# A change to a kernel

A Trainium2 kernel in raw Bass. Each change is traced through the code before it is run; then its result is given, and at the end why.

## The inputs

From the reference program:

~~~python
D_MODEL = 1024
BATCH = 1
SEQ = 256
DEPTH = 2
HEAD_DIM = 64
HEADS_PER_MIXER = 4
N_MIXERS = 4
N_HEADS = N_MIXERS * HEADS_PER_MIXER
MIX_WIDTH = N_HEADS * HEAD_DIM
QKV_WIDTH = 3 * HEADS_PER_MIXER * HEAD_DIM
Q_BLOCK = 128
IDX_HEADS = 8
IDX_DIM = 64
DSA_TOPK = 256
DILATED_PAIRS = ((128, 1), (512, 4), (2048, 16))
MOBA_BLOCK = 256
MOBA_TOPK = 3
N_ALIBI_MIXERS = 3
N_ALIBI_HEADS = N_ALIBI_MIXERS * HEADS_PER_MIXER
ALIBI_MAX_EXP = 8.0
N_IN = N_MIXERS * QKV_WIDTH + IDX_HEADS * IDX_DIM + IDX_DIM + IDX_HEADS
D_FF = 2816
N_EXPERTS = 8
TOP_K_EXPERTS = 2
D_FF_EXPERT = 3584
EXPERT_BLOCK = 128
NORM_EPS = 1e-6
ADA_INIT_SCALE = 0.5
kernel_name = "hybrid_sb_dsa_dilated_moba_moe_block"
_drawn_inputs = setup_inputs
def setup_inputs(seed: int = 0) -> dict:
    key = jax.random.key(seed)
    ks = jax.random.split(key, 17)
    n_dense = (DEPTH + 1) // 2
    n_moe = DEPTH // 2
    f32 = jnp.float32
    def nrm(k, shape, fan_in):
        return jax.random.normal(k, shape, f32) * fan_in ** -0.5
    def gain(k, shape):
        return 1.0 + 0.02 * jax.random.normal(k, shape, f32)
    return {
        'x': jax.random.normal(ks[0], (BATCH, SEQ, D_MODEL), f32),
        'c': jax.random.normal(ks[1], (BATCH, D_MODEL), f32),
        'w_ada': nrm(ks[2], (DEPTH, D_MODEL, 6 * D_MODEL), D_MODEL) * ADA_INIT_SCALE,
        'b_ada': 0.02 * jax.random.normal(ks[3], (DEPTH, 6 * D_MODEL), f32),
        'g_mix': gain(ks[4], (DEPTH, D_MODEL)),
        'w_in': nrm(ks[5], (DEPTH, D_MODEL, N_IN), D_MODEL),
        'g_heads': gain(ks[6], (DEPTH, N_HEADS, HEAD_DIM)),
        'w_out': nrm(ks[7], (DEPTH, MIX_WIDTH, D_MODEL), MIX_WIDTH),
        'g_ffn': gain(ks[8], (DEPTH, D_MODEL)),
        'w_ff_gate': nrm(ks[9], (n_dense, D_MODEL, D_FF), D_MODEL),
        'w_ff_up': nrm(ks[10], (n_dense, D_MODEL, D_FF), D_MODEL),
        'w_ff_down': nrm(ks[11], (n_dense, D_FF, D_MODEL), D_FF),
        'w_router': nrm(ks[12], (n_moe, D_MODEL, N_EXPERTS), D_MODEL),
        'w_exp_gate': nrm(ks[13], (n_moe, N_EXPERTS, D_MODEL, D_FF_EXPERT), D_MODEL),
        'w_exp_up': nrm(ks[14], (n_moe, N_EXPERTS, D_MODEL, D_FF_EXPERT), D_MODEL),
        'w_exp_down': nrm(ks[15], (n_moe, N_EXPERTS, D_FF_EXPERT, D_MODEL), D_FF_EXPERT),
        'g_final': gain(ks[16], (D_MODEL,)),
    }
def setup_inputs(seed=0):
    import zlib
    import numpy as np
    out = dict(_drawn_inputs(seed))
    spreads = {}
    factors = {'g_heads': 3.708, 'g_ffn': 3.318, 'g_final': 2.875}
    for name, (base, spread) in spreads.items():
        noise = np.random.default_rng([zlib.crc32(name.encode()), seed]).standard_normal(out[name].shape)
        drawn = base * np.exp(spread * noise) if base else spread * noise
        out[name] = jnp.asarray(drawn.astype(out[name].dtype))
    for name, factor in factors.items():
        out[name] = (out[name] * factor).astype(out[name].dtype)
    return out
~~~

## The kernel

This version passes the check below. Parts that the changes do not touch are left out, as marked.

~~~python
from contextlib import ExitStack
import numpy as np
import concourse.bass as bass
from concourse import mybir
F32 = mybir.dt.float32
I32 = mybir.dt.int32
U32 = mybir.dt.uint32
ALU = mybir.AluOpType
ACT = mybir.ActivationFunctionType
AX_X = mybir.AxisListType.X
P = 128
T = 256
D = 1024
KC = D // P
DEPTH = 2
HD = 64
NH = 4
MIX = 4
QKV = 3 * NH * HD
IH = 8
DSA_K = T // 4
FF = 2816
NE = 8
FE = 3584
EPS = 1e-6
CW = 512
HC = CW // 2
SLOTS = 7
FJ = -(-FF // CW)
ES = 4
EW = FE // ES
EH = EW // 2
ET = EW // P
KP = KC // 2
BIG = 1e30
ARENA = 8800
TAKEN = -3e38
SQ = P + T
ALIBI = 12
C_IDENT, C_ONES = 0, P
C_FOLD = 2 * P
C_FIRST = C_FOLD + 32
C_TRIU, C_NEGTRI, C_NEGONES, C_SLOT = (C_FIRST + i * P for i in range(4))
C_STICK = C_SLOT + T
C_CAUSAL = C_STICK + SQ
C_IOTA = C_CAUSAL + SQ
C_END = C_IOTA + NE
ADA = 6 * D // CW
GATES = (4, 5, 10, 11)
STICK, SPARSE, DILATED, LOCAL = range(MIX)
SEQ = (STICK, DILATED, LOCAL, SPARSE)
SLOPE_NO = {SPARSE: 0, DILATED: 1, LOCAL: 2}
TOPK_STEPS = DSA_K // 8
# ... lines 54 to 56 left out
    def add(*steps):
        out.extend(steps)
    def proj(*g):
        add(*(("proj", x) for x in g))
    def ada_sum(whole=True):
        i = next(late, None)
        if i is not None:
            add(("sum", i))
            if whole:
                rest()
    def rest():
        add(*[("rest", i) for what, i in out if what == "sum" and ("rest", i) not in out])
    def ada():
        add(*[("ada", i) for what, i in out if what == "sum" and ("ada", i) not in out])
    def head(n, lo, hi):
        if lo <= n < hi:
            add(("score", n))
        if lo <= n - 2 < hi:
            add(("turn", n - 2))
        if lo <= n - 3 < hi:
            add(("pv", n - 3))
            if (n - 3) % NH == NH - 1:
                add(("out", 1 + (n - 3) // NH))
# ... lines 80 to 145 left out
def group_key(l, g):
    if g < 5:
        return ("idxq" if g < 4 else "idxkw", l, 0)
    s, t = divmod(g - 5, 5)
    return ("qk" if t < 4 else "v", l, SEQ[s])
def stream():
    out = [("ada", 0, i) for i in range(4)]
    for l in range(DEPTH):
        for what, n in PLANS[l]:
            key = {"proj": lambda: group_key(l, n), "sum": lambda: ("ada", l, n)}.get(what, lambda: None)()
            if key and key not in out:
                out.append(key)
        out += [("wout", l, 0), ("wout", l, 1)]
# ... lines 159 to 166 left out
PLANS = [plan(l) for l in range(DEPTH)]
STREAM = stream()
BASE = len(STREAM)
SHIFT = -BASE % SLOTS
PLACE = {key: ((i + SHIFT) % SLOTS, (i + SHIFT) // SLOTS) for i, key in enumerate(STREAM)}
FIRST_USE = {s: min(u for a, u in PLACE.values() if a == s) for s in range(SLOTS)}
EARLY = 4
LAST_HEADS = SEQ[-1]
HEADS_ORDER = [m for m in range(MIX) if m != LAST_HEADS] + [LAST_HEADS]
TURNS = (0, 1, 7, 2, 6, 3, 5, 4)
def ada_after(l, at):
    i = STREAM.index(at) + 1
    out = []
    while i < len(STREAM) and STREAM[i][0] == "ada":
        out.append(STREAM[i])
        i += 1
    return out
ADA_ORDER = [k for k in STREAM if k[0] == "ada"]
ADA_NO = {k: n for n, k in enumerate(ADA_ORDER)}
CAPS = (64, 96, 160)
UNITS = {1: [("half", 0)], 2: [("half", 0), ("quarter", 64)], 3: [("wide", 0), ("quarter", 128)],
         4: [("wide", 0), ("wide", 128)]}
TURNED_AT = (0, 2, 4, 3, 5, 7, 8)
ITEMS = {n: sum(2 if kind == "wide" else 1 for kind, _ in units) for n, units in UNITS.items()}
def constants():
    p = np.arange(P)[:, None]
    j = np.arange(P)[None, :]
# ... lines 194 to 216 left out
def build(nc, x, c, w_ada, b_ada, g_mix, w_in, g_heads, w_out, g_ffn, w_ff_gate, w_ff_up, w_ff_down,
          w_router, w_exp_gate, w_exp_up, w_exp_down, g_final, ctab_in, btab_in, out):
    with ExitStack() as ctx:
        def sb(name, shape, dt=F32):
            return ctx.enter_context(nc.sbuf_tensor(name, shape, dt))
        def sem(name):
            return ctx.enter_context(nc.semaphore(name))
# ... lines 224 to 243 left out
        def part(n):
            At.at += n
            assert At.at <= ARENA
            return arena[:, At.at - n:At.at]
# ... lines 248 to 271 left out
        ys = part(2 * D).rearrange("p (q n) -> p q n", q=2)
# ... lines 273 to 275 left out
        selgT = part(2 * T).rearrange("p (q n) -> p q n", q=2)
# ... lines 277 to 301 left out
        TAIL = 2 * KC * EW + ET * D
# ... lines 303 to 307 left out
        def expert_of(eng, r, last=NE - 1):
            return eng.value_load(route_i[0:1, 0, bass.ds(r, 1)], min_val=0, max_val=last)
        def start_of(eng, e):
            return eng.value_load(route_i[0:1, 2, bass.ds(e, 1)], min_val=0, max_val=2 * T)
        def class_of(eng, r):
            return eng.value_load(route_i[0:1, 1, bass.ds(r, 1)], min_val=1, max_val=4)
        gfin = bt[:, 0:3, :].rearrange("p a n -> p (a n)")[:, 0:D]
        bank = [ctx.enter_context(nc.psum_tensor(f"bank{i}", [P, CW], F32)) for i in range(8)]
# ... lines 316 to 340 left out
        full_g = [sem(f"gate_in{i}") for i in range(KP)]
        full_u = [sem(f"up_in{i}") for i in range(KP)]
        full_d = [sem(f"down_in{i}") for i in range(3)]
        g_used, u_used, d_used = sem("gate_pieces_used"), sem("up_pieces_used"), sem("down_pieces_used")
        eg_p, eu_p, esg_a, eh_v = sem("expert_gate"), sem("expert_up"), sem("expert_silu"), sem("expert_hidden")
        et_p, et_a, ey_p = sem("expert_hidden_t"), sem("expert_hidden_t_copied"), sem("expert_out")
        selg_v, sgt_p, sgt_a = sem("scatter_weights"), sem("scatter_transposed"), sem("scatter_matrix")
        ys_a, ys_v, sct_p = sem("expert_out_copied_a"), sem("expert_out_copied_v"), sem("scattered")
        yzero_v, yacc_v = sem("banks_cleared"), sem("y_summed")
# ... lines 350 to 354 left out
        def slot(key, n):
            return ring[:, PLACE[key][0], 0:KC * n].rearrange("p (c n) -> p c n", c=KC)
        def slot_rows(key, nr):
            return ring[:, PLACE[key][0], 0:nr * D].rearrange("p (c n) -> p c n", c=nr)
        def arrived(eng, key):
            s, u = PLACE[key]
            eng.wait_ge(full[s], 16 * (u - FIRST_USE[s] + 1))
        def released(key):
            kind, l, i = key
            turn = SEQ.index(i) if kind in ("qk", "v") else 0
            return {"ada": (ada_p, ADA_NO.get(key, 0) + 1), "idxq": (proj_p, 25 * l + 4), "idxkw": (proj_p, 25 * l + 5),
                    "qk": (proj_p, 25 * l + 9 + 5 * turn), "v": (proj_p, 25 * l + 10 + 5 * turn),
                    "wout": (wo_p, 4 * l + 3 + i), "ffg": (gu_p, min(4 * i + 4, FF // P)),
                    "ffu": (gu_p, min(4 * i + 4, FF // P)), "ffd": (y_p, i + 1 + 3 * (i == FJ - 1))}[kind]
        def released_by(lo, hi):
            return [released(key) for key in STREAM[-SLOTS:] if PLACE[key][0] * KC * CW < hi
                    and (PLACE[key][0] + 1) * KC * CW > lo]
        def done(n, i):
            return i + 1 if i < ITEMS[n] - 1 else 4
        def share(n, i):
            return 1 if i < ITEMS[n] - 1 else 5 - ITEMS[n]
        def before_last(n, i):
            return 1 if i < ITEMS[n] - 2 else 5 - ITEMS[n]
        def turn_bank(no, ch):
            if no % 3 == 1 and ch == 2 * LAST_HEADS + 1:
                return bank[0]
            return bank[4 + ch // 2] if no % 3 == 1 or no == 0 else bank[(0, 1, 4, 6)[ch // 2]]
        def roots_of(lo, hi):
            return st[:, 8:40].rearrange("p (b a) -> p b a", b=2)[:, :, lo:hi]
        def norm_no(l, which):
            return 3 * l + which
        def ff_tiles(j):
            return (min(FF, (j + 1) * CW) - j * CW) // P
# ... lines 388 to 411 left out
            def gate_bias(l, kind):
                a = (3 * kind + 2) * D
                sp.dma_start(gates[:, kind, :], b_ada[l:l + 1, a:a + D].to_broadcast([P, D])).then_inc(s_gbias, 16)
            later = [0, 1]
            def load(key):
                s, u = PLACE[key]
                n = STREAM.index(key)
                if n >= SLOTS:
                    old = STREAM[n - SLOTS]
                    sp.wait_ge(*released(old))
                    if later == [0, 1] and old[0] == "ffg" or later == [1] and old[:2] == ("idxq", 1):
                        kind = later.pop(0)
                        sp.wait_ge(x_v, 4 * kind + 4)
                        gate_bias(1, kind)
                src, dst = source(key)
                sp.dma_start(dst, src).then_inc(full[s], 16)
# ... lines 428 to 446 left out
            def room(J, lo, hi, used, n):
                if J == 0:
                    for s, n in released_by(lo, hi):
                        sp.wait_ge(s, n)
                else:
                    sp.wait_ge(used, n)
# ... lines 453 to 460 left out
                def rows_of(w, lo, n, a, b):
                    return w[0, bass.ds(e, 1), lo:lo + n, a:b].rearrange("e r n -> (e r) n")
# ... lines 463 to 484 left out
        def _(pe):
            mm = nc.tensor.matmul
            def ada_rows(i):
                key = ("ada", 0, i)
                if i >= 2:
                    pe.wait_ge(row_c, i - 1)
                arrived(pe, key)
                for k in range(KC):
                    g = k % 4
                    last = mm(bank[i % 2][32 * g:32 * g + 32, :], cond[:, k:k + 1].to_broadcast([P, 32]),
                              slot(key, CW)[:, k, :], start=(k < 4), stop=(k >= 4))
                last.then_inc(row_p, 1)
            def ada_early(i):
                pe.wait_ge(row_c, i + 1)
                if i:
                    pe.wait_ge(ada_c, i)
                for t in range(4):
                    last = mm(bank[2][:, t:t + 1], early[i % 2][:, t * P:(t + 1) * P], fold[:, 0:1], start=True, stop=True)
                last.then_inc(ada_p, 1)
            def ada(key):
                n = ADA_NO[key]
                pe.wait_ge(ada_c, n)
                pe.wait_ge(acc_r, n + 1 - EARLY)
                if key[2] in GATES:
                    last = mm(bank[2][:, :], ones, acc[:, :], start=True, stop=True)
                else:
                    for q in range(4):
                        last = mm(bank[2][32 * q:32 * q + 32, 0:4], fold,
                                  folded.rearrange("p (t q) -> p q t", q=4)[:, q, :], start=True, stop=True)
                last.then_inc(ada_p, 1)
# ... lines 515 to 532 left out
            def turned(no):
                pe.wait_ge(tr_v, 4 * (no + 1) - (no + 2) // 3)
                pe.wait_ge(tr_a, 4 * (no + 1) + (no + 2) // 3)
            def group(G):
                if G >= 2:
                    pe.wait_ge(proj_c, G - 1)
                return bank[G % 2]
# ... lines 540 to 552 left out
            for l in range(DEPTH):
# ... lines 554 to 556 left out
                def project(g):
# ... lines 558 to 580 left out
                    last.then_inc(proj_p, 1)
                def half(h):
                    return slice(HD * (h % 2), HD * (h % 2) + HD)
                def values(s):
                    return vAB[:, s] if s < 2 else vCD[:, s - 2]
                def index_weights():
                    pe.wait_ge(proj_c, 25 * l + 5)
                    out_bank(0)
                    for b in range(2):
                        last = mm(bank[3][:, b * IH:(b + 1) * IH], iwT[:, b * P:(b + 1) * P], fold[:, 32 - IH:32],
                                  start=True, stop=True)
                    last.then_inc(iw_p, 1)
                def index_scores(h):
                    if h == 0:
                        pe.wait_ge(proj_c, 25 * l + 5)
                    if h >= 4:
                        pe.wait_ge(is_a, IH * l + h - 3)
                    o = bank[4 + h % 4]
                    mm(o[:, 0:P], iq[half(h), h // 2, 0:P], ik[half(h), 0:P], start=True, stop=True)
                    mm(o[:, P:SQ], iq[half(h), h // 2, P:T], ik[half(h), :], start=True, stop=True).then_inc(is_p, 1)
                def stick_scores(h):
                    pe.wait_ge(is_a, IH * l + 5 + h)
                    pe.wait_ge(proj_c, 25 * l + 9)
                    q, k = qkT[half(h), 0, h // 2, :], qkT[half(h), 0, 2 + h // 2, :]
                    mm(bank[4 + h][:, 0:T], k[:, 0:P], q, start=True, stop=True)
                    mm(bank[4 + h][:, T:SQ], k[:, P:T], q[:, P:T], start=True, stop=True).then_inc(z_p, 1)
                def stick_sums(h):
                    if h == 0 and l == 0:
                        pe.wait_ge(s_const2, 16)
                    pe.wait_ge(sp_r, NH * l + h + 1)
                    o = bank[4 + h]
                    mm(o[:, 0:T], ct[:, C_NEGTRI:C_NEGTRI + P], eb[:, h, 0:T], start=True, stop=True)
                    mm(o[:, P:T], ct[:, C_NEGONES:C_NEGONES + P], eb[:, h, T:SQ], start=False, stop=True,
                       skip_group_check=True)
                    mm(o[:, T:SQ], ct[:, C_NEGTRI:C_NEGTRI + P], eb[:, h, T:SQ], start=True, stop=True).then_inc(suf_p, 1)
                def pv(m, h, wt, o):
                    v = values(m)
                    mm(o[:, h * HD:(h + 1) * HD], wt[:, 0:P], v[:, 0, h * HD:(h + 1) * HD], start=True, stop=True)
                    dst = o[:, T + h * HD:T + (h + 1) * HD]
                    mm(dst, wt[:, P:T], v[:, 0, h * HD:(h + 1) * HD], start=True, stop=False)
                    return mm(dst, wt[:, T:SQ], v[:, 1, h * HD:(h + 1) * HD], start=False, stop=True)
                def out_bank(m):
                    if 4 * l + m:
                        pe.wait_ge(o_v, 4 * l + m)
                def stick_out():
                    pe.wait_ge(proj_c, 25 * l + 10)
                    for h in range(NH):
                        pe.wait_ge(stA_a, NH * l + h + 1)
                        if h == 0:
                            out_bank(0)
                        last = pv(0, h, zb[:, h, :], bank[3])
                    last.then_inc(o_p, 1)
# ... lines 633 to 647 left out
                def turn_weights(n):
                    N = ALIBI * l + n
                    pe.wait_ge(e_a, N + 1)
                    if n >= 2:
                        pe.wait_ge(pt_c, N - 1)
                    for t in range(3):
                        last = nc.tensor.transpose(bank[6 + n % 2][:, t * P:(t + 1) * P],
                                                   ex[:, n % 2, t * P:(t + 1) * P], ident)
                    last.then_inc(pt_p, 1)
                def apply(n):
                    m, h = 1 + n // NH, n % NH
                    pe.wait_ge(pt_c, ALIBI * l + n + 1)
                    if h == 0:
                        pe.wait_ge(proj_c, 25 * l + 10 + 5 * m)
                        out_bank(m)
                    pv(m, h, pt[:, n % 2, :], bank[3]).then_inc(o_p, 1)
# ... lines 664 to 698 left out
                if l == 0:
                    n = 0
                    summed = []
                    for j in range(FJ + 1):
# ... lines 703 to 721 left out
                        if j:
# ... lines 723 to 726 left out
                            for b in range(2):
                                for hf in range(2):
                                    for r in range(ff_tiles(j - 1)):
                                        last = mm(bank[4 + 2 * hf + b][:, :], ffT[:, (j - 1) % 2, r, b * P:(b + 1) * P],
                                                  w[:, r, hf * CW:(hf + 1) * CW], start=(j == 1 and r == 0),
                                                  stop=(j == FJ and r == ff_tiles(j - 1) - 1))
                                    if j == FJ or (b, hf) == (1, 1):
                                        last.then_inc(y_p, 1)
            pe.wait_ge(wr_v, 1)
# ... lines 736 to 752 left out
                for k in range(KC):
                    for b in range(2):
                        last = mm(bank[4 * h + k // 2][:, k % 2 * T:(k % 2 + 1) * T], xn[:, b, k * P:(k + 1) * P],
                                  sel[:, b, h * T:(h + 1) * T], start=(b == 0), stop=(b == 1))
                    if k % 2:
                        last.then_inc(gat_p, 1)
            def hidden(r, J, n, i, a, unit, c=0):
                kind, t0 = unit
                w, o, last_item = (eg, eu)[a], bank[a], i == ITEMS[n] - 1
                for k in range(KC):
                    if i == 0 and k % 2 == 0:
                        pe.wait_ge((full_g, full_u)[a][k // 2], 16 * J + 16)
                    if i == 0 and a == 1 and k == 0:
                        pe.wait_ge(sgt_a, r + 1)
                    if kind == "wide":
                        last = mm(o[:, 0:EH], xsT[:, k, t0:t0 + P], w[:, k, c * EH:(c + 1) * EH],
                                  start=(k == 0), stop=(k == KC - 1))
                    else:
                        for c2 in range(2):
                            last = mm(o[64 * c2:64 * c2 + 64, 64 * c2:64 * c2 + EH], xsT[:, k, t0:t0 + 64],
                                      w[:, k, c2 * EH:(c2 + 1) * EH], start=(k == 0), stop=(k == KC - 1))
                    if last_item and k % 2:
                        last.then_inc((g_used, u_used)[a], 1)
                    elif (n == 1 and k == KC - 2) or (not last_item and k == KC - 1):
                        last.then_inc((eg_p, eu_p)[a], 3 if n == 1 else before_last(n, i))
            def quarter(t0, ks):
                for k in ks:
                    for q, w in enumerate((eg, eg, eu, eu)):
                        last = mm(bank[2][32 * q:32 * q + 32, 64 * (q % 2):64 * (q % 2) + EH], xsT[:, k, t0:t0 + 32],
                                  w[:, k, (q % 2) * EH:(q % 2 + 1) * EH], start=(k == 0), stop=(k == KC - 1))
                        if k % 2 and q % 2:
                            last.then_inc(u_used if q == 3 else g_used, 1)
            def turn_hidden(J, n, i, kind, o, c=0):
                if kind != "quarter":
                    pe.wait_ge(eh_v, 4 * J + done(n, i))
                rows_ = slice(64, P) if kind == "quarter" else slice(0, P)
                h, one_ = hs[rows_, i % 2, :], ident[rows_, rows_]
                m = 64 if kind == "quarter" else P
                if kind == "wide":
                    for t in range(3):
                        nc.tensor.transpose(o[:, t * P:(t + 1) * P], h[:, 64 * c + t * P:64 * c + (t + 1) * P], one_)
                    last = mm(o[64 * c:64 * c + 64, 3 * P:4 * P], h[:, 0:64] if c else h[:, 3 * P:EH], ident,
                              start=True, stop=True)
                else:
                    for t in range(4):
                        last = nc.tensor.transpose(o[:, t * m:(t + 1) * m], h[:, t * P:(t + 1) * P], one_)
                last.then_inc(et_p, share(n, i))
            def down(J, n, u, tiles, items):
                kind = UNITS[n][u][0]
                for i in items:
                    pe.wait_ge(et_a, 4 * J + done(n, i))
                for t in tiles:
                    if u == 0 and t % 3 == 0:
                        pe.wait_ge(full_d[t // 3], 16 * J + 16)
                    if kind == "wide":
                        for hf in range(2):
                            last = mm(bank[4 + 2 * u + hf][:, :], hsT[:, u, t * P:(t + 1) * P],
                                      ed[:, t, hf * CW:(hf + 1) * CW], start=False, stop=True, skip_group_check=True)
                    else:
                        m, parts = (64, 2) if kind == "half" else (32, 4)
                        at_ = TURNED_AT[t] * m
                        for c in range(parts):
                            last = mm(bank[4 + 2 * u][m * c:m * c + m, 0:D // parts], hsT[:, u, at_:at_ + m],
                                      ed[:, t, c * (D // parts):(c + 1) * (D // parts)], start=False, stop=True,
                                      skip_group_check=True)
                    if u == len(UNITS[n]) - 1 and t in (2, 5, 6):
                        last.then_inc(d_used, 1)
            ALL = range(ET)
            def step(r, J, n):
                A = UNITS[n][0]
                B = UNITS[n][1] if len(UNITS[n]) > 1 else None
                if n == 1:
                    hidden(r, J, n, 0, 0, A)
                    hidden(r, J, n, 0, 1, A)
                    pe.wait_ge(yzero_v, r + 1)
                    turn_hidden(J, n, 0, "half", bank[3])
                    down(J, n, 0, ALL, (0,))
                elif n == 2:
                    hidden(r, J, n, 0, 0, A)
                    hidden(r, J, n, 0, 1, A)
                    pe.wait_ge(yzero_v, r + 1)
                    quarter(B[1], range(0, 6))
                    turn_hidden(J, n, 0, "half", bank[3])
                    quarter(B[1], range(6, KC))
                    down(J, n, 0, range(0, 2), (0,))
                    pe.wait_ge(eh_v, 4 * J + done(n, 1))
                    down(J, n, 0, range(2, 3), ())
                    turn_hidden(J, n, 1, "quarter", bank[7])
                    down(J, n, 0, range(3, 4), ())
                    down(J, n, 1, range(0, 3), (1,))
                    down(J, n, 0, range(4, 6), ())
                    down(J, n, 1, range(3, 6), ())
                    down(J, n, 0, range(6, 7), ())
                    down(J, n, 1, range(6, 7), ())
                elif n == 3:
                    hidden(r, J, n, 0, 0, A, 0)
                    hidden(r, J, n, 0, 1, A, 0)
                    pe.wait_ge(esg_a, 4 * J + done(n, 0))
                    hidden(r, J, n, 1, 0, A, 1)
                    pe.wait_ge(yzero_v, r + 1)
                    turn_hidden(J, n, 0, "wide", bank[3], 0)
                    hidden(r, J, n, 1, 1, A, 1)
                    quarter(B[1], range(0, 6))
                    turn_hidden(J, n, 1, "wide", bank[7], 1)
                    quarter(B[1], range(6, KC))
                    down(J, n, 0, range(0, 2), (0, 1))
                    pe.wait_ge(eh_v, 4 * J + done(n, 2))
                    down(J, n, 0, range(2, 3), ())
                    turn_hidden(J, n, 2, "quarter", bank[3])
                    down(J, n, 0, range(3, 4), ())
                    down(J, n, 1, range(0, 3), (2,))
                    down(J, n, 0, range(4, 6), ())
                    down(J, n, 1, range(3, 6), ())
                    down(J, n, 0, range(6, 7), ())
                    down(J, n, 1, range(6, 7), ())
                else:
                    hidden(r, J, n, 0, 0, A, 0)
                    hidden(r, J, n, 0, 1, A, 0)
                    pe.wait_ge(esg_a, 4 * J + done(n, 0))
                    hidden(r, J, n, 1, 0, A, 1)
                    pe.wait_ge(yzero_v, r + 1)
                    turn_hidden(J, n, 0, "wide", bank[2], 0)
                    hidden(r, J, n, 1, 1, A, 1)
                    pe.wait_ge(esg_a, 4 * J + done(n, 1))
                    hidden(r, J, n, 2, 0, B, 0)
                    turn_hidden(J, n, 1, "wide", bank[3], 1)
                    hidden(r, J, n, 2, 1, B, 0)
                    pe.wait_ge(esg_a, 4 * J + done(n, 2))
                    hidden(r, J, n, 3, 0, B, 1)
                    pe.wait_ge(et_a, 4 * J + done(n, 0))
                    turn_hidden(J, n, 2, "wide", bank[2], 0)
                    hidden(r, J, n, 3, 1, B, 1)
                    down(J, n, 0, range(0, 3), (0, 1))
                    turn_hidden(J, n, 3, "wide", bank[3], 1)
                    down(J, n, 0, range(3, 4), ())
                    down(J, n, 1, range(0, 3), (2, 3))
                    down(J, n, 0, range(4, 6), ())
                    down(J, n, 1, range(3, 6), ())
                    down(J, n, 0, range(6, 7), ())
                    down(J, n, 1, range(6, 7), ())
            def scatter_matrix(r, n):
                pe.wait_ge(selg_v, r + 1)
                for q in range(2 if n > 2 else 1):
                    for b in range(2):
                        last = nc.tensor.transpose(bank[1][:, q * T + b * P:q * T + (b + 1) * P],
                                                   selg[:, b, q * P:(q + 1) * P], ident)
                last.then_inc(sgt_p, 1)
            def scatter(r, n):
                tiles = range(2 if n > 2 else 1)
                for hf in range(2):
                    pe.wait_ge((ys_a, ys_v)[hf], r + 1)
                    for b in range(2):
                        for q in tiles:
                            last = mm(bank[(2, 6)[hf] + b][:, :], selgT[:, q, b * P:(b + 1) * P],
                                      ys[:, q, hf * CW:(hf + 1) * CW], start=(q == 0), stop=(q == tiles[-1]))
                        last.then_inc(sct_p, 1)
            pe.wait_ge(route_v, 1)
            def expert(r, n):
                scatter_matrix(r, n)
                with pe.Fori(0, ES) as s:
                    step(r, r * ES + s, n)
                scatter(r, n)
            PE = (mybir.EngineType.PE,)
# ... lines 916 to 929 left out
        def _(ve):
            ts, tt, stt = nc.vector.tensor_scalar, nc.vector.tensor_tensor, nc.vector.scalar_tensor_tensor
            ttr = nc.vector.tensor_tensor_reduce
            count = {}
            def signal(ins, s):
                ins.then_inc(s, 1)
                count[s.name] = count.get(s.name, 0) + 1
            def own(s):
                ve.wait_ge(s, count[s.name])
            def then(ins):
                signal(ins, dv)
                own(dv)
# ... lines 942 to 979 left out
            def ada_copy(i):
                ve.wait_ge(row_p, i + 1)
                if i >= 2:
                    ve.wait_ge(ada_p, i - 1)
                signal(nc.vector.tensor_copy(early[i % 2][:, :], bank[i % 2][:, :]), row_c)
            taken = [0]
            def ada_take_all(keys):
                while taken[0] <= ADA_NO[keys[-1]]:
                    ada_take(ADA_ORDER[taken[0]])
                    taken[0] += 1
            def ada(keys, wait=True):
                for key in keys:
                    if ADA_NO[key]:
                        ada_take_all([ADA_ORDER[ADA_NO[key] - 1]])
                    ada_sum(key)
                if wait and keys:
                    ada_take_all(keys)
            def norm(no, b):
                ve.wait_ge(sq_r, 2 * no + b + 1)
                then(nc.vector.reciprocal(st[:, 4 + b:5 + b], st[:, 2 + b:3 + b]))
                for hf in range(2):
                    half = slice(hf * CW, (hf + 1) * CW)
                    signal(ts(xn[:, b, half], xs[:, b, half], st[:, 4 + b:5 + b], None, ALU.mult), xn_r)
            def turned(no):
# ... lines 1004 to 1006 left out
                for k in (0, 1, 2) if which == 1 else (0, 1, 4, 5):
# ... lines 1008 to 1016 left out
                    signal(ins, tr_v)
            def add_to_x(kind, hf, b, n):
                tmp = zb.rearrange("p h n -> p (h n)")[:, (n % 2) * CW:(n % 2 + 1) * CW]
                own(ada_c)
                if count.get(x_v.name, 0) > 1:
                    ve.wait_ge(x_v, count[x_v.name] - 1)
                then(tt(tmp, bank[4 + 2 * hf + b][:, :], gates[:, kind, hf * CW:(hf + 1) * CW], ALU.mult))
                part = xs[:, b, hf * CW:(hf + 1) * CW]
                signal(tt(part, part, tmp, ALU.add), x_v)
# ... lines 1026 to 1039 left out
            def biased(l, n):
                N = ALIBI * l + n
# ... lines 1042 to 1053 left out
            def weights_out(l, n):
                ve.wait_ge(pt_p, ALIBI * l + n + 1)
                if n >= 2:
                    ve.wait_ge(o_p, 13 * l + 1 + n - 1)
                signal(nc.vector.tensor_copy(pt[:, n % 2, :], bank[6 + n % 2][:, 0:SQ]), pt_c)
            def head_sums(m, o):
                own(o_v)
                then(tt(sq, o, o, ALU.mult))
                signal(nc.vector.tensor_reduce(st[:, 8:40].rearrange("p (b a) -> p b a", b=2)[:, :, m * NH:(m + 1) * NH],
                                               sq.rearrange("p b (a d) -> p b a d", d=HD), AX_X, ALU.add), hr_v)
# ... lines 1064 to 1077 left out
            def heads_normed(m):
                o = xn[:, :, m * T:(m + 1) * T].rearrange("p b (a d) -> p b a d", d=HD)
                signal(tt(o, o, roots_of(m * NH, (m + 1) * NH).unsqueeze(3).to_broadcast([P, 2, NH, HD]), ALU.mult), on_v)
            def index_sum(l, h):
                ve.wait_ge(is_a, IH * l + h + 1)
                if h:
                    own(is_v)
                elif l == 0:
                    ve.wait_ge(s_const2, 16)
                before = sc[:, 0, :] if h else ct[:, C_CAUSAL:C_CAUSAL + SQ]
                r = relu[:, h % 2, :]
                stt(sc[:, 0, 0:P], r[:, 0:P], iw[:, 0, h:h + 1], before[:, 0:P], ALU.mult, ALU.add)
                signal(stt(sc[:, 0, P:SQ], r[:, P:SQ], iw[:, 1, h:h + 1], before[:, P:SQ], ALU.mult, ALU.add), is_v)
            def top8(t):
                if t == 0:
                    own(is_v)
                a, b = sc[:, t % 2, :], sc[:, 1 - t % 2, :]
                for lo, hi in ((0, P), (P, SQ)):
                    then(nc.vector.max(v8, a[:, lo:hi]))
                    then(nc.vector.match_replace(b[:, lo:hi], v8, a[:, lo:hi], TAKEN))
                if t == TOPK_STEPS - 1:
                    then(ts(selm, sc[:, 0, :], TAKEN / 2, BIG, ALU.is_gt, ALU.mult))
# ... lines 1100 to 1250 left out
            def gathered(h):
                for g in (0, 2):
                    ve.wait_ge(gat_p, 4 * h + g + 1)
                    for k in (2 * g, 2 * g + 1):
                        signal(ts(xall[:, k, h * T:(h + 1) * T], bank[4 * h + g][:, k % 2 * T:(k % 2 + 1) * T],
                                  acol[:, 1, 1, k:k + 1], mcol[:, 1, 24 + k:25 + k], ALU.mult, ALU.add), dv)
                own(dv)
                ve.wait_ge(xall_a, 2 * h + 2)
            def window(r):
                t0 = 0 if isinstance(r, int) else start_of(ve, expert_of(ve, r, NE))
                nc.vector.tensor_copy(xsT[:, :, :], xall[:, :, bass.ds(t0, T)]).then_inc(xsT_v, 1)
            def scatter_weights(r):
                e = 0 if isinstance(r, int) else expert_of(ve, r, NE)
                for b in range(2):
                    last = ts(selg[:, b, :], slots, pos[:, b, bass.ds(e, 1)], gate[:, b, bass.ds(e, 1)],
                              ALU.is_equal, ALU.mult)
                last.then_inc(selg_v, 1)
            def clear_banks():
                for i in range(4):
                    last = nc.vector.memset(bank[4 + i][:, :], 0.0)
                last.then_inc(yzero_v, 1)
            def up_ready(J, n, i):
                if i == ITEMS[n] - 1:
                    ve.wait_ge(u_used, 4 * J + 4)
                else:
                    ve.wait_ge(eu_p, 3 * J + (i + 1 if i < ITEMS[n] - 2 else 3))
            def step(J, n):
                i = 0
                for kind, _ in UNITS[n]:
                    for c in range(2 if kind == "wide" else 1):
                        ve.wait_ge(esg_a, 4 * J + done(n, i))
                        up_ready(J, n, i)
                        rows_, o = (slice(64, P), bank[2]) if kind == "quarter" else (slice(0, P), bank[1])
                        n_ = EH if kind == "wide" else CW
                        tt(hs[rows_, i % 2, 0:n_], sg[rows_, i % 2, 0:n_], o[rows_, 0:n_], ALU.mult).then_inc(eh_v, share(n, i))
                        i += 1
            def expert_end(r, n):
                window(r + 1)
                scatter_weights(r + 1)
                ve.wait_ge(d_used, 3 * ES * r + 3 * ES)
                if n < 3:
                    last = nc.vector.tensor_copy(ys[0:64, 0, CW:D], bank[4][64:P, :])
                else:
                    last = nc.vector.tensor_copy(ys[:, 0, CW:D], bank[5][:, :])
                if n in (2, 3):
                    s0, q = (64, 0) if n == 2 else (0, 1)
                    for c in (2, 3):
                        last = nc.vector.tensor_copy(ys[s0:s0 + 32, q, c * T:(c + 1) * T],
                                                     bank[6][32 * c:32 * c + 32, 0:T])
                elif n == 4:
                    last = nc.vector.tensor_copy(ys[:, 1, CW:D], bank[7][:, :])
                last.then_inc(ys_v, 1)
            scatter_weights(0)
            gathered(0)
            window(0)
            gathered(1)
            clear_banks()
            signal(nc.vector.memset(ys, 0.0), dv)
            signal(nc.vector.memset(yacc, 0.0), yacc_v)
            with ve.Fori(0, NE) as r:
                which = class_of(ve, r)
                for n in range(1, 5):
                    with ve.If(which == n):
                        with ve.Fori(0, ES) as s:
                            step(r * ES + s, n)
                        expert_end(r, n)
                ve.wait_ge(yacc_v, 4 * r + 1)
                for hf in range(2):
                    for b in range(2):
                        ve.wait_ge(sct_p, 4 * r + 2 * hf + b + 1)
                        y_ = yacc[:, b, hf * CW:(hf + 1) * CW]
                        tt(y_, y_, bank[(2, 6)[hf] + b][:, :], ALU.add).then_inc(yacc_v, 1)
                ve.wait_ge(yacc_v, 4 * r + 5)
                clear_banks()
            ve.wait_ge(yacc_v, 4 * NE + 1)
            for b in range(2):
                then(tt(yacc[:, b, :], yacc[:, b, :], gates[:, 1, :], ALU.mult))
                signal(tt(xs[:, b, :], xs[:, b, :], yacc[:, b, :], ALU.add), x_v)
            own(x_v)
            ve.wait_ge(s_gfin, 16)
# ... lines 1331 to 1335 left out
        def _(ae):
# ... lines 1337 to 1364 left out
            def copied(l, g):
                G = 25 * l + g
# ... lines 1367 to 1381 left out
            def exps(l, n):
                N = ALIBI * l + n
                ae.wait_ge(n_v, N + 1)
                if n >= 2:
                    ae.wait_ge(pt_p, N - 1)
                act(ex[:, n % 2, 0:P], neg[:, n % 2, 0:P], ACT.Exp, bias=mn[:, 0, n:n + 1], scale=-1.0,
                    accum_out=den[:, 0, n:n + 1])
                act(ex[:, n % 2, P:SQ], neg[:, n % 2, P:SQ], ACT.Exp, bias=mn[:, 1, n:n + 1], scale=-1.0,
                    accum_out=den[:, 1, n:n + 1]).then_inc(e_a, 1)
# ... lines 1391 to 1445 left out
                    ins.then_inc(xall_a, 1)
            def silu(J, n, i):
                if i == ITEMS[n] - 1:
                    ae.wait_ge(g_used, 4 * J + 4)
                else:
                    ae.wait_ge(eg_p, 3 * J + (i + 1 if i < ITEMS[n] - 2 else 3))
                if UNITS[n][-1][0] == "quarter" and i == ITEMS[n] - 1:
                    ins = act(sg[64:P, i % 2, :], bank[2][0:64, :], ACT.Silu)
                elif UNITS[n][0][0] == "half":
                    ins = act(sg[:, i % 2, :], bank[0][:, :], ACT.Silu)
                else:
                    ins = act(sg[:, i % 2, 0:EH], bank[0][:, 0:EH], ACT.Silu)
                ins.then_inc(esg_a, share(n, i))
            def turned_hidden(J, n, i, u, c, o):
                kind = UNITS[n][u][0]
                ae.wait_ge(et_p, 4 * J + done(n, i))
                if kind == "wide":
                    act(hsT[:, u, 3 * c * P:3 * (c + 1) * P], o[:, 0:3 * P], ACT.Copy)
                    ins = act(hsT[64 * c:64 * c + 64, u, 6 * P:7 * P], o[64 * c:64 * c + 64, 3 * P:4 * P], ACT.Copy)
                else:
                    m = 64 if kind == "half" else 32
                    act(hsT[64:P, u, 8 * m:9 * m], o[64:P, m:2 * m], ACT.Copy)
                    act(hsT[0:64, u, 8 * m:9 * m], o[0:64, 6 * m:7 * m], ACT.Copy)
                    ins = act(hsT[:, u, 0:8 * m], o[:, 0:8 * m], ACT.Copy)
                ins.then_inc(et_a, share(n, i))
            def step(J, n):
                if n == 1:
                    silu(J, n, 0)
                    turned_hidden(J, n, 0, 0, 0, bank[3])
                elif n == 2:
                    silu(J, n, 0)
                    turned_hidden(J, n, 0, 0, 0, bank[3])
                    silu(J, n, 1)
                    turned_hidden(J, n, 1, 1, 0, bank[7])
                elif n == 3:
                    silu(J, n, 0)
                    silu(J, n, 1)
                    turned_hidden(J, n, 0, 0, 0, bank[3])
                    turned_hidden(J, n, 1, 0, 1, bank[7])
                    silu(J, n, 2)
                    turned_hidden(J, n, 2, 1, 0, bank[3])
                else:
                    silu(J, n, 0)
                    silu(J, n, 1)
                    turned_hidden(J, n, 0, 0, 0, bank[2])
                    silu(J, n, 2)
                    turned_hidden(J, n, 1, 0, 1, bank[3])
                    silu(J, n, 3)
                    turned_hidden(J, n, 2, 1, 0, bank[2])
                    turned_hidden(J, n, 3, 1, 1, bank[3])
            def scatter_matrix(r, n):
                tiles = 2 if n > 2 else 1
                ae.wait_ge(sgt_p, r + 1)
                act(selgT[:, 0:tiles, :].rearrange("p q n -> p (q n)"), bank[1][:, 0:tiles * T], ACT.Copy).then_inc(sgt_a, 1)
            def expert_end(r, n):
                ae.wait_ge(d_used, 3 * ES * r + 3 * ES)
                if n < 3:
                    ins = act(ys[0:64, 0, 0:CW], bank[4][0:64, :], ACT.Copy)
                else:
                    ins = act(ys[:, 0, 0:CW], bank[4][:, :], ACT.Copy)
                if n in (2, 3):
                    s0, q = (64, 0) if n == 2 else (0, 1)
                    for c in (0, 1):
                        ins = act(ys[s0:s0 + 32, q, c * T:(c + 1) * T], bank[6][32 * c:32 * c + 32, 0:T], ACT.Copy)
                elif n == 4:
                    ins = act(ys[:, 1, 0:CW], bank[6][:, :], ACT.Copy)
                ins.then_inc(ys_a, 1)
            ae.wait_ge(route_v, 1)
            with ae.Fori(0, NE) as r:
                which = class_of(ae, r)
# ... lines 1516 to 1522 left out
def kernel(**inputs):
# ... lines 1524 to 1530 left out
    args = [nc.dram_tensor(n, a.shape, F32, kind="ExternalInput").ap() for n, a in arrays.items()]
    args.append(nc.dram_tensor("out", (1, T, D), F32, kind="ExternalOutput").ap())
# ... lines 1533 to 1536 left out
~~~

## The check

Each version is built for the chip and then run in the instruction-level simulator with its race detector on. The run must end, and the outputs must be finite and agree with the reference within bounds. A version can fail by a data race, a semaphore race, a deadlock, NaN or inf, wrong values, a read of memory that it has not written, or a refusal by the build. The simulator fills memory that was never written with NaN and refuses most reads of bytes that still belong to an earlier tile. The race detector takes semaphore waits and drains, with what follows from them, as order. Queue order serves between TensorE's matmuls and transposes, except in the row-tile case below; on another engine it does not order a compute instruction's write after an earlier compute instruction's read, whatever the distance. It also counts as data races, when nothing orders them, two engines on one PSUM bank and 32-partition quadrant, reads included; two matmuls from different row tiles of one tiling mode into one bank and quadrant; and two Pool instructions in which different Q7 cores both read or both write the same 16 partitions, the cores being counted from each operand's start partition. A wait on an engine's compute instruction covers its earlier compute instructions. Most reads of SBUF or PSUM bytes last written under another tensor's name are refused, padding included.

## Change 1, to the kernel above

~~~diff
--- before.py
+++ after.py
@@ -184,7 +184,7 @@
 ADA_ORDER = [k for k in STREAM if k[0] == "ada"]
 ADA_NO = {k: n for n, k in enumerate(ADA_ORDER)}
 CAPS = (64, 96, 160)
-UNITS = {1: [("half", 0)], 2: [("half", 0), ("quarter", 64)], 3: [("wide", 0), ("quarter", 128)],
+UNITS = {1: [("half", 0)], 2: [("quarter", 64), ("half", 0)], 3: [("quarter", 128), ("wide", 0)],
          4: [("wide", 0), ("wide", 128)]}
 TURNED_AT = (0, 2, 4, 3, 5, 7, 8)
 ITEMS = {n: sum(2 if kind == "wide" else 1 for kind, _ in units) for n, units in UNITS.items()}
@@ -756,13 +756,13 @@
                                   sel[:, b, h * T:(h + 1) * T], start=(b == 0), stop=(b == 1))
                     if k % 2:
                         last.then_inc(gat_p, 1)
-            def hidden(r, J, n, i, a, unit, c=0):
+            def hidden(r, J, n, i, a, unit, c=0, ks=range(KC)):
                 kind, t0 = unit
                 w, o, last_item = (eg, eu)[a], bank[a], i == ITEMS[n] - 1
-                for k in range(KC):
+                for k in ks:
                     if i == 0 and k % 2 == 0:
                         pe.wait_ge((full_g, full_u)[a][k // 2], 16 * J + 16)
-                    if i == 0 and a == 1 and k == 0:
+                    if i == (1 if n in (2, 3) else 0) and a == 1 and k == 0:
                         pe.wait_ge(sgt_a, r + 1)
                     if kind == "wide":
                         last = mm(o[:, 0:EH], xsT[:, k, t0:t0 + P], w[:, k, c * EH:(c + 1) * EH],
@@ -775,13 +775,16 @@
                         last.then_inc((g_used, u_used)[a], 1)
                     elif (n == 1 and k == KC - 2) or (not last_item and k == KC - 1):
                         last.then_inc((eg_p, eu_p)[a], 3 if n == 1 else before_last(n, i))
-            def quarter(t0, ks):
-                for k in ks:
+            def quarter(J, n, t0):
+                for k in range(KC):
+                    if k % 2 == 0:
+                        pe.wait_ge(full_g[k // 2], 16 * J + 16)
+                        pe.wait_ge(full_u[k // 2], 16 * J + 16)
                     for q, w in enumerate((eg, eg, eu, eu)):
                         last = mm(bank[2][32 * q:32 * q + 32, 64 * (q % 2):64 * (q % 2) + EH], xsT[:, k, t0:t0 + 32],
                                   w[:, k, (q % 2) * EH:(q % 2 + 1) * EH], start=(k == 0), stop=(k == KC - 1))
-                        if k % 2 and q % 2:
-                            last.then_inc(u_used if q == 3 else g_used, 1)
+                        if k == KC - 1 and q % 2:
+                            last.then_inc((eg_p, eu_p)[q // 2], before_last(n, 0))
             def turn_hidden(J, n, i, kind, o, c=0):
                 if kind != "quarter":
                     pe.wait_ge(eh_v, 4 * J + done(n, i))
@@ -828,40 +831,39 @@
                     turn_hidden(J, n, 0, "half", bank[3])
                     down(J, n, 0, ALL, (0,))
                 elif n == 2:
-                    hidden(r, J, n, 0, 0, A)
-                    hidden(r, J, n, 0, 1, A)
+                    quarter(J, n, A[1])
+                    hidden(r, J, n, 1, 0, B)
                     pe.wait_ge(yzero_v, r + 1)
-                    quarter(B[1], range(0, 6))
-                    turn_hidden(J, n, 0, "half", bank[3])
-                    quarter(B[1], range(6, KC))
-                    down(J, n, 0, range(0, 2), (0,))
-                    pe.wait_ge(eh_v, 4 * J + done(n, 1))
-                    down(J, n, 0, range(2, 3), ())
-                    turn_hidden(J, n, 1, "quarter", bank[7])
-                    down(J, n, 0, range(3, 4), ())
+                    pe.wait_ge(eh_v, 4 * J + done(n, 0))
+                    hidden(r, J, n, 1, 1, B, 0, range(0, 2))
+                    turn_hidden(J, n, 0, "quarter", bank[3])
+                    hidden(r, J, n, 1, 1, B, 0, range(2, KC))
+                    down(J, n, 0, range(0, 3), (0,))
+                    turn_hidden(J, n, 1, "half", bank[7])
+                    down(J, n, 0, range(3, 5), ())
                     down(J, n, 1, range(0, 3), (1,))
-                    down(J, n, 0, range(4, 6), ())
+                    down(J, n, 0, range(5, 6), ())
                     down(J, n, 1, range(3, 6), ())
                     down(J, n, 0, range(6, 7), ())
                     down(J, n, 1, range(6, 7), ())
                 elif n == 3:
-                    hidden(r, J, n, 0, 0, A, 0)
-                    hidden(r, J, n, 0, 1, A, 0)
-                    pe.wait_ge(esg_a, 4 * J + done(n, 0))
-                    hidden(r, J, n, 1, 0, A, 1)
+                    quarter(J, n, A[1])
+                    hidden(r, J, n, 1, 0, B, 0)
                     pe.wait_ge(yzero_v, r + 1)
-                    turn_hidden(J, n, 0, "wide", bank[3], 0)
-                    hidden(r, J, n, 1, 1, A, 1)
-                    quarter(B[1], range(0, 6))
-                    turn_hidden(J, n, 1, "wide", bank[7], 1)
-                    quarter(B[1], range(6, KC))
-                    down(J, n, 0, range(0, 2), (0, 1))
-                    pe.wait_ge(eh_v, 4 * J + done(n, 2))
-                    down(J, n, 0, range(2, 3), ())
-                    turn_hidden(J, n, 2, "quarter", bank[3])
-                    down(J, n, 0, range(3, 4), ())
-                    down(J, n, 1, range(0, 3), (2,))
-                    down(J, n, 0, range(4, 6), ())
+                    pe.wait_ge(eh_v, 4 * J + done(n, 0))
+                    hidden(r, J, n, 1, 1, B, 0, range(0, 2))
+                    turn_hidden(J, n, 0, "quarter", bank[3])
+                    hidden(r, J, n, 1, 1, B, 0, range(2, KC))
+                    pe.wait_ge(esg_a, 4 * J + done(n, 1))
+                    hidden(r, J, n, 2, 0, B, 1)
+                    pe.wait_ge(et_a, 4 * J + done(n, 0))
+                    turn_hidden(J, n, 1, "wide", bank[3], 0)
+                    hidden(r, J, n, 2, 1, B, 1)
+                    down(J, n, 0, range(0, 3), (0,))
+                    turn_hidden(J, n, 2, "wide", bank[5], 1)
+                    down(J, n, 0, range(3, 5), ())
+                    down(J, n, 1, range(0, 3), (1, 2))
+                    down(J, n, 0, range(5, 6), ())
                     down(J, n, 1, range(3, 6), ())
                     down(J, n, 0, range(6, 7), ())
                     down(J, n, 1, range(6, 7), ())
@@ -1288,15 +1290,16 @@
                 window(r + 1)
                 scatter_weights(r + 1)
                 ve.wait_ge(d_used, 3 * ES * r + 3 * ES)
+                first_ = bank[4 if n in (1, 4) else 6]
                 if n < 3:
-                    last = nc.vector.tensor_copy(ys[0:64, 0, CW:D], bank[4][64:P, :])
+                    last = nc.vector.tensor_copy(ys[0:64, 0, CW:D], first_[64:P, :])
                 else:
-                    last = nc.vector.tensor_copy(ys[:, 0, CW:D], bank[5][:, :])
+                    last = nc.vector.tensor_copy(ys[:, 0, CW:D], bank[5 if n == 4 else 7][:, :])
                 if n in (2, 3):
                     s0, q = (64, 0) if n == 2 else (0, 1)
                     for c in (2, 3):
                         last = nc.vector.tensor_copy(ys[s0:s0 + 32, q, c * T:(c + 1) * T],
-                                                     bank[6][32 * c:32 * c + 32, 0:T])
+                                                     bank[4][32 * c:32 * c + 32, 0:T])
                 elif n == 4:
                     last = nc.vector.tensor_copy(ys[:, 1, CW:D], bank[7][:, :])
                 last.then_inc(ys_v, 1)
@@ -1449,9 +1452,9 @@
                     ae.wait_ge(g_used, 4 * J + 4)
                 else:
                     ae.wait_ge(eg_p, 3 * J + (i + 1 if i < ITEMS[n] - 2 else 3))
-                if UNITS[n][-1][0] == "quarter" and i == ITEMS[n] - 1:
+                if UNITS[n][0][0] == "quarter" and i == 0:
                     ins = act(sg[64:P, i % 2, :], bank[2][0:64, :], ACT.Silu)
-                elif UNITS[n][0][0] == "half":
+                elif UNITS[n][-1][0] == "half":
                     ins = act(sg[:, i % 2, :], bank[0][:, :], ACT.Silu)
                 else:
                     ins = act(sg[:, i % 2, 0:EH], bank[0][:, 0:EH], ACT.Silu)
@@ -1474,16 +1477,16 @@
                     turned_hidden(J, n, 0, 0, 0, bank[3])
                 elif n == 2:
                     silu(J, n, 0)
+                    silu(J, n, 1)
                     turned_hidden(J, n, 0, 0, 0, bank[3])
-                    silu(J, n, 1)
                     turned_hidden(J, n, 1, 1, 0, bank[7])
                 elif n == 3:
                     silu(J, n, 0)
                     silu(J, n, 1)
                     turned_hidden(J, n, 0, 0, 0, bank[3])
-                    turned_hidden(J, n, 1, 0, 1, bank[7])
                     silu(J, n, 2)
-                    turned_hidden(J, n, 2, 1, 0, bank[3])
+                    turned_hidden(J, n, 1, 1, 0, bank[3])
+                    turned_hidden(J, n, 2, 1, 1, bank[5])
                 else:
                     silu(J, n, 0)
                     silu(J, n, 1)
@@ -1499,14 +1502,15 @@
                 act(selgT[:, 0:tiles, :].rearrange("p q n -> p (q n)"), bank[1][:, 0:tiles * T], ACT.Copy).then_inc(sgt_a, 1)
             def expert_end(r, n):
                 ae.wait_ge(d_used, 3 * ES * r + 3 * ES)
+                first_ = bank[4 if n in (1, 4) else 6]
                 if n < 3:
-                    ins = act(ys[0:64, 0, 0:CW], bank[4][0:64, :], ACT.Copy)
+                    ins = act(ys[0:64, 0, 0:CW], first_[0:64, :], ACT.Copy)
                 else:
-                    ins = act(ys[:, 0, 0:CW], bank[4][:, :], ACT.Copy)
+                    ins = act(ys[:, 0, 0:CW], first_[:, :], ACT.Copy)
                 if n in (2, 3):
                     s0, q = (64, 0) if n == 2 else (0, 1)
                     for c in (0, 1):
-                        ins = act(ys[s0:s0 + 32, q, c * T:(c + 1) * T], bank[6][32 * c:32 * c + 32, 0:T], ACT.Copy)
+                        ins = act(ys[s0:s0 + 32, q, c * T:(c + 1) * T], bank[4][32 * c:32 * c + 32, 0:T], ACT.Copy)
                 elif n == 4:
                     ins = act(ys[:, 1, 0:CW], bank[6][:, :], ACT.Copy)
                 ins.then_inc(ys_a, 1)
~~~

### Trace

1. Hunks in order.
 - `UNITS`: classes 2 and 3 put the quarter unit first, so `u`, `i` and output banks swap.
 - `hidden`: gains `ks`; the `sgt_a` wait moves to `i == 1` for classes 2 and 3.
 - `quarter`: own `full_g`/`full_u` waits; increments `eg_p`/`eu_p` instead of `g_used`/`u_used`; writes bank 2.
 - PE `step`, n == 2 and n == 3: new order; turns into banks 3, 7 and 5; `yzero_v` wait after the quarter.
 - DVE `expert_end`: reads bank 6 or 7 for the first tile, bank 4 for the quarter.
 - ACT `silu`: quarter is `i == 0`, half is tested on the last unit.
 - ACT `step`: call order and banks follow PE.
 - ACT `expert_end`: banks 6 and 4.

2. Counts for `UNITS`. ITEMS stay 1, 2, 3, 4. For n = 2, done is 1, 4 and share 1, 3; `before_last(2, 0)` is 3. For n = 3, done is 1, 2, 4 and share 1, 1, 2; `before_last` is 1 for i = 0 and 2 for i = 1. So `eg_p` gains 3 per step in both classes. `silu` waits at J = 0: n = 2, i = 0 needs 3; n = 3, i = 0 needs 1 and i = 1 needs 3. Those agree.

3. `hidden` with split `ks`. Does `ks` break an accumulation or a count? `start=(k == 0)` falls in `range(0, 2)` and `stop` in `range(2, KC)`. The last item increments at k = 1, 3, 5, 7, so `u_used` gains 4 across the two calls. The loader may refill a piece after `g_used`; the quarter read it earlier on the PE queue, and the Trainium skill's TensorE page says MATMULs complete in program order. Bank 1 holds the scatter transposes until ACT copies them; the first bank 1 writer is now item 1 with a = 1, where `sgt_a` is awaited. Closed by that line.

4. `quarter` operands and arrival. `full_g[k // 2]` and `full_u[k // 2]` are awaited at 16 * J + 16 for k = 0, 2, 4, 6, so all weight pieces are covered for later items. Column tiles at 0, 32, 64, 96 share a row tile of 128, as before. Legal.

5. `quarter` position. Who last touched bank 2 before the new first instruction of `step`? At the end of expert r - 1, PE `scatter` writes `bank[(2, 6)[hf] + b]`, that is banks 2, 3, 6, 7. DVE then runs `tt(y_, y_, bank[(2, 6)[hf] + b][:, :], ALU.add).then_inc(yacc_v, 1)`, waits on `yacc_v`, and `clear_banks()` raises `yzero_v`. The count is 1 before the loop and r + 1 when the reads of expert r - 1 are over.

6. The old code put `pe.wait_ge(yzero_v, r + 1)` before `quarter(...)`. The new code has `quarter(J, n, A[1])`, then `hidden(r, J, n, 1, 0, B)`, then the `yzero_v` wait. Take r = 1, s = 0, J = 4, n = 2. PE has just issued `scatter(0, n)`, then `scatter_matrix(1, n)`, whose wait is `selg_v >= 2`. That increment comes from `scatter_weights(r + 1)` in DVE `expert_end(0, n)`, ahead of the `ys` copies and ahead of the `yacc` adds. It covers earlier DVE work only.

7. Could another wait close it? The `full_g`/`full_u` waits at 80 are DMA arrivals, and the printed room function makes a refill wait on `used` counts raised by PE. `sgt_a` has not been awaited yet and ACT raises it after `sgt_p` alone. `window(r + 1)` is also issued before the adds, so an `xsT_v` wait would not help. Within the printed code nothing between `scatter(0, n)` and the quarter of expert 1 waits on `yacc_v` or `yzero_v`. The PE expert loop is partly left out, but its visible expert body is complete, and that body's own `yzero_v` wait is the line that carried this order.

8. The two accesses: PE matmuls with start at k = 0 write bank 2, partitions 0 to 127, columns 0 to 511; DVE reads all of bank 2 for hf = 0, b = 0. They share all four quadrants. The Trainium skill's PSUM page has a PE write and a VectorE read on one bank and quadrant collide, with no arbitration, and asks for a semaphore guard by bank. At r = 0 there are no prior adds, so trouble needs a class 2 or 3 expert at r of 1 or more. There are 512 assignments over 8 experts, averaging 64; uneven random counts make several between 65 and 160 near certain. The middle trips s = 1, 2 and the last s = 3 are clean, since `yzero_v` was passed at s = 0.

9. Bank 2 between steps: the next quarter overwrites what ACT and DVE read for i = 0. PE passed `eh_v >= 4J + 1` before, and DVE reached it after `esg_a`. Ordered.

10. Class 3 reuse. Bank 0: `esg_a` 4J + 2 precedes item 2. Bank 1: the `eh_v` wait in `turn_hidden` for i = 1 precedes item 2 with a = 1. Bank 3: `et_a` 4J + 1 precedes the second turn. Slot 0 of `sg` and `hs`: `silu(2)` waits for `g_used`, which PE raises after the `eh_v` wait and the quarter transposes. All ordered.

11. Banks 5 and 7. In class 3 `down` writes bank 4 for the quarter and 6, 7 for the wide unit, so bank 5 is free; class 2 uses 4 and 6, so 7 is free. A transpose clearing bits there does no harm after `clear_banks`, since zero plus value and overwrite agree.

12. `expert_end`. Class 2 reads bank 6 rows 0:64 on ACT and 64:P on DVE, disjoint quadrants; class 3 splits banks 6 and 7. Bank 4 quadrants 0, 1 go to ACT and 2, 3 to DVE. `scatter` reuses bank 6 after `ys_a` then `ys_v`. The quarter still lands at `ys` row 64 or tile 1. Item order matches on PE, ACT and DVE, so no cycle of waits appears.

13. Weighing. Counts, slots and the new banks close. The one fault is the quarter's bank 2 write hoisted above `yzero_v`, against DVE's unfinished add of the preceding expert's scattered output. The detector needs only the absence of order, so timing hardly rescues it; wrong values would be a later consequence. The forecast is a data race on bank 2.

Verdict before the run: it fails with a data race (chance of passing: 4 in 100).

### Result

The version failed with a data race.

~~~text
PsumBankConflict: PSUM bank conflict (core 0): PE WRITE(bank2) and the earlier DVE READ(bank2) both use PSUM bank 2, partitions 0-31, and nothing orders them: the earlier instruction is DVE instruction #701 and engine PE is only synchronized with DVE instructions through #700.
Prior Instruction I-6052 : DVE TensorTensor wait:S[scattered]>=R[DVE_tmp_6048] out=[dt.float32@arena_set+2048:[[8800, 128], [1, 512]]] in=[dt.float32@arena_set+2048:[[8800, 128], [1, 512]], dt.float32@bank2_set:[[512, 128], [1, 512]]] op=AluOpType.add  update:S[y_summed]++1
Current Instruction I-3726 :  PE Matmult wait:S[up_in0]>=R[PE_tmp_3722] out=[dt.float32@bank2_set:[[512, 32], [1, 448]]] in=[dt.float32@ring_set:[[28672, 128], [1, 448]], dt.float32@hT_set+128:[[2048, 128], [1, 32]]] start_tensor_calc=True stop_tensor_calc=False tile_size=(128, 32) tile_position=(0, 0) 
~~~

## Trying a fix

Steps 5 to 8 found this. PE WRITE(bank2) is the first `quarter` matmul, after its `up_in0` wait; DVE #701 is the `yacc` add reading bank 2, while PE is synchronized only through #700. The `yzero_v` wait must precede `quarter` in both classes.

~~~diff
--- before.py
+++ after.py
@@ -832,7 +832,7 @@
                     down(J, n, 0, ALL, (0,))
                 elif n == 2:
+                    pe.wait_ge(yzero_v, r + 1)
                     quarter(J, n, A[1])
                     hidden(r, J, n, 1, 0, B)
-                    pe.wait_ge(yzero_v, r + 1)
                     pe.wait_ge(eh_v, 4 * J + done(n, 0))
                     hidden(r, J, n, 1, 1, B, 0, range(0, 2))
@@ -848,7 +848,7 @@
                     down(J, n, 1, range(6, 7), ())
                 elif n == 3:
+                    pe.wait_ge(yzero_v, r + 1)
                     quarter(J, n, A[1])
                     hidden(r, J, n, 1, 0, B, 0)
-                    pe.wait_ge(yzero_v, r + 1)
                     pe.wait_ge(eh_v, 4 * J + done(n, 0))
                     hidden(r, J, n, 1, 1, B, 0, range(0, 2))
~~~

`yzero_v` at r + 1 follows all four adds of expert r - 1, so the quarter's bank 2 write is ordered. DVE reaches that count from `scatter` increments PE has already issued, so no cycle of waits arises. No count or space changes. The remaining risk is a fault the first one hid in the new turns into banks 3, 5 and 7 or the output copies; recounting those waits shows none. Chance of passing: 88 in 100.

The patched version passed the check.

The run confirms that `yzero_v` ahead of `quarter` removes the conflict in the check; the patched version was not run on a chip. It cures the fault with more order than needed: `quarter` must follow the first `yacc` add, but now waits for all four and `clear_banks()`. Work on the first item can no longer overlap them. A `yacc_v` wait for that first add would be narrower, with r = 0 handled separately.

## Why change 1 failed

The deciding rule is in the Trainium skill's PSUM page: two engines on one bank and quadrant must be ordered, and overlap raises `PSUM_COLLISION` with wrong data. Before the change, item 0 used banks 0 and 1, and `yzero_v` was awaited before `quarter` wrote bank 2. The hazard is therefore real on a chip; whether the two overlap in time there was not run.

The trace in hindsight. Steps 5 to 8 decided it. Step 7 allowed for the partly omitted PE expert loop, and the result settles that no hidden wait ordered the pair. Step 8's "near certain" class counts were a guess; the reported `quarter` shows that a class 2 or 3 expert did follow another. The patched version keeps the item order, the counts and the banks of the change, which steps 2 to 4 and 9 to 12 had checked, and it passed.

To carry over. When a matmul is moved ahead of a semaphore wait at the head of a loop body, list which other engines may still read or write its PSUM bank and quadrants at the end of the preceding trip, and check that the remaining waits cover those accesses rather than only earlier work of the same engines.
